# A change to a kernel

A Trainium2 kernel in Tile for eight cores. Each change is traced through the code before it is run; then its result is given, and at the end why.

## The inputs

From the reference program:

~~~python
D_MODEL = 1024
BATCH = 1
SEQ = 1024
DEPTH = 2
DEC_BATCH = 1
DEC_SEQ = 1024
PAST_LEN = 128
HEAD_DIM = 64
A_HEADS = 8
B_HEADS = 8
B_KV_HEADS = 2
A_WIDTH = A_HEADS * HEAD_DIM
B_WIDTH = B_HEADS * HEAD_DIM
B_KV_WIDTH = B_KV_HEADS * HEAD_DIM
MIX_WIDTH = A_WIDTH + B_WIDTH
ATTN_IN = 3 * A_WIDTH + B_WIDTH + 2 * B_KV_WIDTH + MIX_WIDTH
DILATED_PATTERNS = ((128, 1), (512, 4), (2048, 16))
ROPE_THETA = 500000.0
ROPE_DIM = HEAD_DIM // 4
AXIAL_THETA = 10000.0
GRID_W = 64
Q_BLOCK = 128
POOL_WINDOWS = (2, 4, 8, 16)
POOL_GROUPS = 4
POOL_WIDTH = D_MODEL
POOL_GROUP_DIM = POOL_WIDTH // POOL_GROUPS
NORM_EPS = 1e-6
NEG_INF = -1e30
kernel_name = 'hybrid_dilated_axial_pool_encoder'
_drawn_inputs = setup_float32
def setup_float32(seed: int = 0) -> dict:
    key = jax.random.key(0)
    ks = jax.random.split(key, 20)
    n_attn = (DEPTH + 1) // 2
    n_pool = DEPTH // 2
    f32 = jnp.float32
    nrm = lambda k, shp: jax.random.normal(k, shp, f32)
    return {
        'x_prompt': nrm(ks[0], (BATCH, SEQ, D_MODEL)),
        'x_sample': nrm(ks[1], (DEC_BATCH, DEC_SEQ, D_MODEL)),
        'c_prompt': nrm(ks[2], (BATCH, D_MODEL)),
        'c_sample': nrm(ks[3], (DEC_BATCH, D_MODEL)),
        'ada_w': nrm(ks[4], (DEPTH, D_MODEL, 3 * D_MODEL)) * (0.3 * D_MODEL ** -0.5),
        'ada_b': nrm(ks[5], (DEPTH, 3 * D_MODEL)) * 0.01,
        'pre_norm': 1.0 + 0.05 * nrm(ks[6], (DEPTH, D_MODEL)),
        'post_norm': 1.0 + 0.05 * nrm(ks[7], (DEPTH, D_MODEL)),
        'attn_w_in': nrm(ks[8], (n_attn, D_MODEL, ATTN_IN)) * D_MODEL ** -0.5,
        'attn_q_norm': 1.0 + 0.05 * nrm(ks[9], (n_attn, HEAD_DIM)),
        'attn_k_norm': 1.0 + 0.05 * nrm(ks[10], (n_attn, HEAD_DIM)),
        'attn_w_out': nrm(ks[11], (n_attn, MIX_WIDTH, D_MODEL)) * MIX_WIDTH ** -0.5,
        'pool_w_in': nrm(ks[12], (n_pool, D_MODEL, 2 * POOL_WIDTH)) * D_MODEL ** -0.5,
        'pool_w_grp': nrm(ks[13], (n_pool, POOL_GROUPS, POOL_GROUP_DIM, POOL_GROUP_DIM)) * POOL_GROUP_DIM ** -0.5,
        'pool_scale': 1.0 + 0.1 * nrm(ks[14], (n_pool, POOL_WIDTH)),
        'pool_w_out': nrm(ks[15], (n_pool, POOL_WIDTH, D_MODEL)) * POOL_WIDTH ** -0.5,
    }
def setup_float32(seed=0):
    import zlib
    import numpy as np
    out = dict(_drawn_inputs(seed))
    spreads = {}
    factors = {'ada_b': 3.244,
     'pre_norm': 3.012,
     'post_norm': 4.116,
     'attn_q_norm': 8.0,
     'attn_k_norm': 8.0,
     'pool_scale': 3.119}
    for name, (base, spread) in spreads.items():
        noise = np.random.default_rng([zlib.crc32(name.encode()), seed]).standard_normal(out[name].shape)
        drawn = base * np.exp(spread * noise) if base else spread * noise
        out[name] = __import__('jax').numpy.asarray(drawn.astype(out[name].dtype))
    for name, factor in factors.items():
        out[name] = (out[name] * factor).astype(out[name].dtype)
    return out
def setup_inputs():
    return {k: jnp.asarray(v).astype(jnp.bfloat16) for k, v in setup_float32(0).items()}
~~~

## The kernel

This version passes the check below.

~~~python
import contextlib
import numpy as np
import concourse.bass as bass
from concourse import mybir
from concourse.replica_groups import get_cc_xor_peer_info
F32 = mybir.dt.float32
BF = mybir.dt.bfloat16
H16 = mybir.dt.float16
ACT = mybir.ActivationFunctionType
ALU = mybir.AluOpType
AX = mybir.AxisListType
ET = mybir.EngineType
GROUPS = [list(range(8))]
MESH = ("core_a", "core_b", "hbm")
NT = 144
LNEXP = "natural_log_exp_and_others"
def input_shard_spec():
    return {"ada_w": (None, None, MESH), "ada_b": (None, MESH)}
def _bf(a):
    import ml_dtypes
    return np.ascontiguousarray(a.astype(ml_dtypes.bfloat16))
def _h(a):
    return np.ascontiguousarray(a.astype(np.float16))
def _tables():
    t = np.arange(1024, dtype=np.float64)
    T = {}
    inv = 500000.0 ** (-np.arange(0, 16, 2) / 16.0)
    ang = t[None, :] * inv[:, None]
    c = np.ones((64, 1024))
    s = np.zeros((64, 1024))
    c[0:8] = np.cos(ang)
    c[8:16] = np.cos(ang)
    s[0:8] = np.sin(ang)
    s[8:16] = -np.sin(ang)
    pa = np.zeros((128, 128))
    for h in (0, 64):
        for i in range(8):
            pa[h + i + 8, h + i] = 1
            pa[h + i, h + i + 8] = 1
    T["cA"] = _h(np.concatenate([c, c]))
    T["sA"] = _h(np.concatenate([s, s]))
    inv = 10000.0 ** (-np.arange(0, 32, 2) / 32.0)
    row = np.floor(t / 64)
    col = t % 64
    c = np.zeros((64, 1024))
    s = np.zeros((64, 1024))
    pb = np.zeros((64, 64))
    for o, pos in ((0, row), (32, col)):
        ang = pos[None, :] * inv[:, None]
        c[o:o + 16] = np.cos(ang)
        c[o + 16:o + 32] = np.cos(ang)
        s[o:o + 16] = -np.sin(ang)
        s[o + 16:o + 32] = np.sin(ang)
        for i in range(16):
            pb[o + i + 16, o + i] = 1
            pb[o + i, o + i + 16] = 1
    T["cB"] = _h(np.concatenate([c, c]))
    T["sB"] = _h(np.concatenate([s, s]))
    e64 = np.eye(64)
    z = np.zeros((64, 64))
    pbd = np.block([[pb, z], [z, pb]])
    dup_i = np.zeros((128, 128))
    dup_i[0:64] = np.concatenate([e64, e64], 1)
    dup_p = np.zeros((128, 128))
    dup_p[0:64] = np.concatenate([pb, pb], 1)
    on = np.kron(np.eye(2), np.ones((64, 64))) / 64.0
    ond = np.zeros((128, 128))
    ond[0:64] = 1 / 64.0
    ident = np.eye(128)
    onesH = np.zeros((128, 64))
    onesH[:, 0:16] = 1
    onesH[:, 48:64] = 1
    T["mh"] = _h(np.concatenate([ident, pa, pbd, dup_i, dup_p, on, ond, np.ones((128, 128)), onesH], 1))
    T["mb"] = _bf(np.concatenate([ident, ident * (-1.0 / 64)], 1))
    p = np.arange(128)[:, None]
    cc = np.arange(256)[None, :]
    nat = (cc - p >= 0) & (cc - p <= 128)
    NEG = -60000.0
    mult = []
    for b in range(2):
        d = 128 * b + p - cc
        mult.append((np.abs(d) <= 64).astype(int) + (d % 4 == 0))
    mult = np.stack(mult, 1)
    lg = np.where(mult == 0, NEG, np.where(mult == 2, np.log(2.0), 0.0))
    mx = np.where(mult == 0, NEG, 0.0)
    nm = np.where(nat, 0.0, NEG)
    T["mk"] = _h(np.concatenate([nm, lg.reshape(128, 512), mx.reshape(128, 512)], 1))
    T["mn"] = _bf(np.tile(np.where(nat, 3e38, 0.0), (1, 2)))
    pc = np.zeros((8, 128, 530))
    for r in range(8):
        tt = 128 * r + np.arange(128)
        for g, w in enumerate((1, 2, 4, 8)):
            cnt = np.clip(tt + w, 0, 1024) - np.clip(tt - w, 0, 1024)
            pc[r, :, 128 * g:128 * g + 128] = 1.0 / cnt
        m = np.ones(16)
        if r == 0:
            m[0:8] = 0
        if r == 7:
            m[8:16] = 0
        pc[r, :, 512:528] = m
        pc[r, :, 528] = 1.0 - r // 4
        pc[r, :, 529] = r // 4
    T["pc"] = _h(pc)
    return T
def kernel(tc, ins, outs):
    nc = tc.nc
    T = {k: nc.inline_tensor(v, name="tb_" + k) for k, v in _tables().items()}
    es = contextlib.ExitStack()
    with es:
        es.enter_context(nc.allow_non_contiguous_dma("small vectors"))
        es.enter_context(nc.allow_low_precision("fp16/bf16 operands"))
        es.enter_context(tc.manual_schedule(engines={ET.PE, ET.Activation, ET.DVE, ET.SP}))
        _body(tc, nc, T, ins, outs, es)
def _body(tc, nc, T, ins, outs, es):
    W = es.enter_context(tc.sbuf_pool(name="w", bufs=1))
    PS = es.enter_context(tc.psum_pool(name="ps", bufs=1))
    E = es.enter_context(tc.sbuf_pool(name="early", bufs=1))
    S1 = es.enter_context(tc.sbuf_pool(name="scr", bufs=2))
    mm, act, vec = nc.tensor.matmul, nc.scalar.activation, nc.vector
    def po(name):
        return [PS.tile([128, 512], F32, name=f"{name}_{hf}", tag="o", bufs=4) for hf in range(2)]
    def pst(name, shape=(128, 512), dt=F32):
        return PS.tile(list(shape), dt, name=name, tag="st", bufs=2)
    def pmx(name, shape=(128, 512), dt=F32):
        return PS.tile(list(shape), dt, name=name, tag="mx", bufs=2)
    QB, KV, QA, KA, VA, GA, GB = range(7)
    cT = W.tile([128, 2, 8], BF, name="cT")
    for q, k in enumerate(("c_prompt", "c_sample")):
        nc.sync.dma_start(out=cT[:, q, :], in_=ins[k][0].rearrange("(p k) -> p k", k=8))
    adaw = [E.tile([128, 8, 384], BF, name="adaw0", tag="big3"), W.tile([128, 8, 384], BF, name="adaw1", tag="aw")]
    nc.sync.dma_start(out=adaw[0][:], in_=ins["ada_w"][0].rearrange("(p k) n -> p k n", k=8))
    mh = W.tile([128, 8 * 128 + 64], H16, name="mh")
    mb = W.tile([128, 256], BF, name="mb")
    xb = E.tile([128, 8, 1024], BF, name="xb", tag="big0")
    win = W.tile([128, 8, 7, 128], BF, name="win")
    wsrc = ins["attn_w_in"][0].rearrange("(k p) n -> p k n", p=128)
    x0 = [W.tile([128, 1024], BF, name=f"x0_{s}") for s in range(2)]
    rope = W.tile([128, 4, 1024], H16, name="rope")
    adab = W.tile([128, 2, 3], BF, name="adab")
    vecs = W.tile([128, 5, 8], BF, name="vecs")
    gn = W.tile([128, 2], BF, name="gn")
    pc = W.tile([128, 530], H16, name="pc")
    VEC = (("pre_norm", 0), ("pre_norm", 1), ("post_norm", 0), ("post_norm", 1), ("pool_scale", 0))
    def lvec(eng, i):
        k, l = VEC[i]
        eng.dma_start(out=vecs[:, i, :], in_=ins[k][l].rearrange("(k p) -> p k", p=128))
    nc.scalar.dma_start(out=adab[:, 0, :], in_=ins["ada_b"][0].rearrange("(c p) -> p c", p=128))
    nc.scalar.dma_start(out=mh[:, 0:128], in_=T["mh"][:, 0:128])
    for arm in tc.SwitchCoreId([ET.SP], n=128):
        r = arm.logical % 8
        src = (ins["x_prompt"] if r < 4 else ins["x_sample"])[0].rearrange("(i p) n -> p i n", p=128)
        for q in range(4):
            nc.sync.dma_start(out=xb[:, 2 * q:2 * q + 2, :], in_=src[:, 2 * q:2 * q + 2, :])
        nc.sync.dma_start(out=pc[:, 512:530], in_=T["pc"][r, :, 512:530])
    lvec(nc.sync, 0)
    ident = mh[:, 0:128]
    permA, permB = mh[:, 128:256], mh[:, 256:384]
    onesB, ones = mh[:, 640:768], mh[:, 896:1024]
    identb, nident = mb[:, 0:128], mb[:, 128:256]
    small = W.tile([128, 64], F32, name="small")
    mhalf = small[:, 0:8]
    nc.gpsimd.memset(small[:, 0:8], -0.5)
    epst = small[:, 8:9]
    vec.memset(epst, 1e-6)
    A = es2 = None
    es2 = contextlib.ExitStack()
    A = es2.enter_context(tc.sbuf_pool(name="attn", bufs=1))
    S2 = es2.enter_context(tc.sbuf_pool(name="scr2", bufs=2))
    SP_ = es2.enter_context(tc.sbuf_pool(name="p", bufs=6))
    late = []
    def aug(nm, val, eng):
        t = A.tile([128, 1024], H16, name=nm)
        def f():
            eng.memset(t[64:128, :], 0.0)
            if val:
                eng.memset(t[64:65, :], val)
        if eng is vec:
            f()
        else:
            late.append(f)
        return t
    kBa = aug("kBa", 64.0, vec)
    qBa = [aug(f"qBa{h}", 0.0, vec) for h in range(2)]
    kAa = [aug(f"kAa{h}", 64.0, nc.gpsimd) for h in range(2)]
    qAa = [aug(f"qAa{h}", 0.0, nc.gpsimd) for h in range(2)]
    mzB = A.tile([128, 2, 8, 65], BF, name="mzB")
    nc.gpsimd.memset(mzB[:], 0.0)
    mzA = A.tile([128, 2, 16, 65], BF, name="mzA")
    mxp = A.tile([128, 2, 8, 2], F32, name="mxp")
    vnA = [A.tile([128, 8, 128], BF, name=f"vnA{h}") for h in range(2)]
    vcA = [A.tile([128, 8, 128], BF, name=f"vcA{h}") for h in range(2)]
    vB = [A.tile([128, 8, 128], BF, name=f"vB{h}") for h in range(2)]
    y = [A.tile([128, 8, 128], BF, name=f"y{g}") for g in range(2)]
    ya = [W.tile([128, 8, 128], BF, name=f"ya{g}") for g in range(2)]
    scs = W.tile([128, 2, 8], F32, name="scs")
    tnh = W.tile([128, 2, 8], F32, name="tnh")
    act(tnh[:], cT[:], ACT.Tanh, scale=0.5)
    nc.scalar.preload_act_table_set(LNEXP)
    vec.scalar_tensor_tensor(out=scs[:], in0=tnh[:], scalar=1.0, in1=cT[:], op0=ALU.add, op1=ALU.mult)
    scf = W.tile([128, 8, 2], H16, name="scf")
    vec.tensor_scalar(out=scf[:].rearrange("p k s -> p s k"), in0=scs[:], scalar1=0.5, scalar2=None, op0=ALU.mult)
    modl = [W.tile([128, 3, 2], F32, name=f"modl{l}") for l in range(2)]
    moda = [W.tile([128, 8, 3, 2], F32, name=f"moda{l}") for l in range(2)]
    def ada_mm(l, pm, ct):
        for k in range(8):
            mm(pm[:, ct, :], lhsT=adaw[l][:, k, 128 * ct:128 * ct + 128], rhs=scf[:, k, :], start=(k == 0), stop=(k == 7))
    def ada_send(l, pm):
        vec.tensor_tensor(out=modl[l][:], in0=pm[:], in1=adab[:, l, :].unsqueeze(2).to_broadcast([128, 3, 2]), op=ALU.add)
        if l == 0:
            vec.tensor_copy(win[:, 0:1, QB, 0:1].rearrange("p a b -> p (a b)"), modl[0][:, 0, 0:1])
        with tc.collective(replica_groups=GROUPS, shared_outs=[moda[l][:]], sems=1) as cc:
            inc = cc.remote_dma_broadcast_einops(moda[l][:], modl[l][:], remote_sem=cc.sems[0], repeat="R p c s -> S p R c s")
            cc.wait_inc(cc.sems[0], inc, acquire=[moda[l][:]])
    pm = pst("pm0", (128, 3, 2))
    for ct in range(3):
        ada_mm(0, pm, ct)
    ada_send(0, pm)
    for f in late:
        f()
    for arm in tc.SwitchCoreId([ET.SP], n=128):
        r = arm.logical % 8
        s, j = r // 4, r % 4
        def wl(ct, col, n=128, o=0):
            nc.sync.dma_start(out=win[:, :, ct, o:o + n], in_=wsrc[:, :, col:col + n])
        wl(QB, 1536 + 128 * j)
        wl(KV, 2048 + 64 * (j // 2), 64, 0)
        wl(KV, 2176 + 64 * (j // 2), 64, 64)
        nc.sync.dma_start(out=mh[:, 128:], in_=T["mh"][:, 128:])
        for o in (0, 64):
            nc.sync.dma_start(out=gn[o:o + 64, 0:1], in_=ins["attn_q_norm"][0].rearrange("(p o) -> p o", o=1))
        nc.sync.dma_start(out=gn[0:64, 1:2], in_=ins["attn_k_norm"][0].rearrange("(p o) -> p o", o=1))
        for i, k in enumerate(("cB", "sB")):
            nc.sync.dma_start(out=rope[:, i, :], in_=T[k][:])
        nc.sync.dma_start(out=mb[:], in_=T["mb"][:])
        wl(QA, 128 * j)
        wl(KA, 512 + 128 * j)
        for i, k in enumerate(("cA", "sA")):
            nc.sync.dma_start(out=rope[:, 2 + i, :], in_=T[k][:])
        wl(GB, 2304 + 512 + 128 * j)
        nc.sync.dma_start(out=adab[:, 1, :], in_=ins["ada_b"][1].rearrange("(c p) -> p c", p=128))
        nc.sync.dma_start(out=adaw[1][:], in_=ins["ada_w"][1].rearrange("(p k) n -> p k n", k=8))
        wl(VA, 1024 + 128 * j)
        wl(GA, 2304 + 128 * j)
        for q, xx in enumerate((ins["x_prompt"], ins["x_sample"])):
            nc.sync.dma_start(out=x0[q][:], in_=xx[0, 128 * r:128 * r + 128, :])
    for arm in tc.SwitchCoreId([ET.SP], n=128):
        nc.sync.dma_start(out=pc[:, 0:512], in_=T["pc"][arm.logical % 8, :, 0:512])
    mk = W.tile([128, 1280], H16, name="mk")
    nc.sync.dma_start(out=mk[:], in_=T["mk"][:])
    mn = W.tile([128, 512], BF, name="mn")
    nc.sync.dma_start(out=mn[:], in_=T["mn"][:])
    for i in range(1, 5):
        lvec(nc.sync, i)
    ssx = W.tile([128, 8], F32, name="ssx")
    rsx = W.tile([128, 8], F32, name="rsx")
    xn = E.tile([128, 8, 1024], H16, name="xn", tag="big1")
    hT = E.tile([128, 8, 1024], H16, name="hT", tag="big3")
    ph = [[PS.tile([128, 2, 512], H16, name=f"ph{hf}{kk}", tag=("o", ("st", "mx")[kk % 2])[hf], bufs=(4, 2)[hf]) for kk in range(4)] for hf in range(2)]
    def x_stats(q):
        i = 2 * q
        scr = S1.tile([128, 1024], BF, name="scr")
        act(scr[:], xb[:, i, :], ACT.Square, accum_out=ssx[:, i:i + 1])
        scr = S1.tile([128, 1024], BF, name="scr")
        vec.tensor_tensor_reduce(out=scr[:], in0=xb[:, i + 1, :], in1=xb[:, i + 1, :], op0=ALU.mult, op1=ALU.add, scale=1.0, scalar=0.0, accum_out=ssx[:, i + 1:i + 2])
        sl = slice(i, i + 2)
        act(rsx[:, sl], ssx[:, sl], ACT.Ln, scale=1.0 / 1024, bias=epst)
        act(rsx[:, sl], rsx[:, sl], ACT.Exp, scale=-0.5)
    def x_n(i):
        if i == 7:
            act(xn[:, i, :], xb[:, i, :], ACT.Copy, scale=rsx[:, i:i + 1])
        else:
            (nc.gpsimd if i in (1, 3) else vec).tensor_scalar(out=xn[:, i, :], in0=xb[:, i, :], scalar1=rsx[:, i:i + 1], scalar2=None, op0=ALU.mult)
    def x_tr(i):
        c = 128 * (i % 4)
        for k in range(8):
            nc.tensor.transpose(ph[i // 4][k // 2][:, k % 2, c:c + 128], xn[:, i, 128 * k:128 * k + 128], ident)
    a0 = W.tile([128, 8], F32, name="a0")
    m0v = moda[0][:].rearrange("p r c s -> p (r c) s")
    selF = W.tile([128, 2], F32, name="selF")
    gs = W.tile([128, 2], F32, name="gs")
    pk = W.tile([128, 4, 8], F32, name="pk")
    def pick_mod():
        vec.tensor_scalar(out=pk[:, 0:2, :], in0=m0v[:, 0:16, 0].rearrange("p (a k) -> p a k", a=2), scalar1=selF[:, 0:1], scalar2=None, op0=ALU.mult)
        vec.scalar_tensor_tensor(out=pk[:, 2:4, :], in0=m0v[:, 0:16, 1].rearrange("p (a k) -> p a k", a=2), scalar=selF[:, 1:2], in1=pk[:, 0:2, :], op0=ALU.mult, op1=ALU.add)
        vec.scalar_tensor_tensor(out=a0[:], in0=pk[:, 3, :], scalar=1.0, in1=vecs[:, 0, :], op0=ALU.add, op1=ALU.mult)
    sh0 = pk[:, 2, :]
    KORD = (0, 2, 1, 3, 4, 6, 5, 7)
    def h_half(hf, ks=KORD):
        sl = slice(512 * hf, 512 * hf + 512)
        for k in ks:
            src = ph[hf][k // 2][:, k % 2, :]
            if k % 4 < 2 or k == 7:
                vec.tensor_scalar(out=hT[:, k, sl], in0=src, scalar1=a0[:, k:k + 1], scalar2=sh0[:, k:k + 1], op0=ALU.mult, op1=ALU.add)
            else:
                act(hT[:, k, sl], src, ACT.Identity, scale=a0[:, k:k + 1], bias=sh0[:, k:k + 1])
    def proj_half(o, ct, hf):
        for k in KORD:
            mm(o[hf][:], lhsT=win[:, k, ct, :], rhs=hT[:, k, 512 * hf:512 * hf + 512], start=(k == KORD[0]), stop=(k == KORD[-1]))
    x_stats(0)
    x_stats(1)
    x_n(0)
    x_n(1)
    x_stats(2)
    x_n(2)
    x_n(3)
    x_stats(3)
    for i in (4, 5, 6, 7):
        x_n(i)
    for i in (0, 2, 1, 4, 5, 3, 6, 7):
        x_tr(i)
    vec.tensor_copy(selF[:], pc[:, 528:530])
    pick_mod()
    nc.gpsimd.memset(mzA[:], 0.0)
    for h in range(2):
        o1 = 64 * (1 - h)
        for t in (vB[h], vnA[h], vcA[h]):
            nc.gpsimd.memset(t[:, :, o1:o1 + 64], 1.0)
    hal = [W.tile([128, 2, 64], H16, name=f"hal{q}") for q in range(2)]
    for q in range(2):
        nc.gpsimd.memset(hal[q][:], 0.0)
    eb = [W.tile([128, 2, 64], H16, name=f"eb{q}") for q in range(2)]
    h_half(0)
    oqb, okv = po("pjQB"), po("pjKV")
    proj_half(oqb, QB, 0)
    h_half(1)
    vec.tensor_scalar(out=gs[:, 0:1], in0=gn[:, 0:1], scalar1=0.125, scalar2=None, op0=ALU.mult)
    vec.tensor_copy(gs[0:64, 1:2], gn[0:64, 1:2])
    proj_half(okv, KV, 0)
    pwsrc = ins["pool_w_in"][0].rearrange("(k p) n -> p k n", p=128)
    sqt = {nm: S1.tile([128, 1024], BF, name="sq" + nm, tag="scr") for nm in "qk"}
    rst = {nm: A.tile([128, 1024], H16, name="rs" + nm) for nm in "qk"}
    qg = A.tile([128, 1024], H16, name="qg", tag="base", bufs=2)
    kg = A.tile([128, 1024], H16, name="kg", tag="base", bufs=2)
    vTB = A.tile([128, 1024], BF, name="vTB")
    rt = {}
    def b_evac(nm, o, np_, hf):
        sl = slice(512 * hf, 512 * hf + 512)
        if nm == "q":
            vec.tensor_scalar(out=qg[:, sl], in0=o[hf][:], scalar1=gs[:, 0:1], scalar2=None, op0=ALU.mult)
        elif hf:
            vec.tensor_scalar(out=kg[0:64, sl], in0=o[hf][0:64, :], scalar1=gs[0:64, 1:2], scalar2=None, op0=ALU.mult)
        else:
            act(kg[0:64, sl], o[hf][0:64, :], ACT.Copy, scale=gs[0:64, 1:2])
        act(sqt[nm][0:np_, sl], o[hf][0:np_, :], ACT.Square)
        rt[nm, hf] = t2 = S2.tile([128, 512], H16, name="rt2", tag="rt2", bufs=3)
        nc.gpsimd.tensor_tensor(out=t2[0:np_, :], in0=(qg if nm == "q" else kg)[0:np_, sl], in1=rope[0:np_, 0, sl], op=ALU.mult)
    def b_mm(nm, np_, hf):
        sl = slice(512 * hf, 512 * hf + 512)
        pq = pmx(f"pq{nm}{hf}")
        mm(pq[0:np_, :], lhsT=onesB[0:np_, 0:np_], rhs=sqt[nm][0:np_, sl], start=True, stop=True)
        pp = pst(f"pp{nm}{hf}")
        base = qg if nm == "q" else kg
        mm(pp[0:np_, :], lhsT=permB[0:np_, 0:np_], rhs=base[0:np_, sl], start=True, stop=True)
        ln = S2.tile([128, 512], F32, name="ln", tag="f5", bufs=4)
        act(ln[0:np_, :], pq[0:np_, :], ACT.Ln, bias=epst[0:np_, :])
        act(rst[nm][0:np_, sl], ln[0:np_, :], ACT.Exp, scale=-0.5)
        t2 = rt[nm, hf]
        t1 = S2.tile([128, 512], H16, name="rt1")
        vec.tensor_tensor(out=t1[0:np_, :], in0=pp[0:np_, :], in1=rope[0:np_, 1, sl], op=ALU.mult)
        t3 = S2.tile([128, 512], H16, name="rt3")
        vec.tensor_tensor(out=t3[0:np_, :], in0=t1[0:np_, :], in1=t2[0:np_, :], op=ALU.add)
        for h, o in enumerate(qBa if nm == "q" else [kBa]):
            hs = slice(64 * h, 64 * h + 64)
            vec.tensor_tensor(out=o[0:64, sl], in0=t3[hs, :], in1=rst[nm][hs, sl], op=ALU.mult)
    b_evac("q", oqb, 128, 0)
    b_evac("k", okv, 64, 0)
    proj_half(oqb, QB, 1)
    b_mm("q", 128, 0)
    b_evac("q", oqb, 128, 1)
    proj_half(okv, KV, 1)
    b_evac("k", okv, 64, 1)
    b_mm("k", 64, 0)
    def smaxB(h, i, kh):
        ss = pmx(f"sb{h}{i}{kh}")
        mm(ss[:], lhsT=qBa[h][:, 128 * i:128 * i + 128], rhs=kBa[:, 512 * kh:512 * kh + 512], start=True, stop=True)
        vec.tensor_reduce(out=mxp[:, h, i, kh:kh + 1], in_=ss[:], axis=AX.X, op=ALU.max)
    def rowB(h):
        vec.tensor_tensor(out=mzB[:, h, :, 64], in0=mxp[:, h, :, 0], in1=mxp[:, h, :, 1], op=ALU.max)
        for hf in range(2):
            pr = pmx(f"prB{h}{hf}")
            for c in range(4):
                mm(pr[0:65, 128 * c:128 * c + 128], lhsT=mzB[:, h, 4 * hf + c, :], rhs=nident, start=True, stop=True)
            (nc.scalar.copy, vec.tensor_copy)[hf](qBa[h][64:65, 512 * hf:512 * hf + 512], pr[64:65, :])
    class Bg:
        def __init__(self):
            self.q, self.late = [], []
        def add(self, f):
            self.q.append(f)
        def at(self, d, f):
            self.late.append([d, f])
        def step(self, n=1):
            for _ in range(n):
                for e in list(self.late):
                    e[0] -= 1
                    if e[0] < 0:
                        self.late.remove(e)
                        e[1]()
                if self.q:
                    self.q.pop(0)()
        def drain(self):
            while self.q or self.late:
                self.step()
    bg = Bg()
    def add_proj(ct, nm, evac):
        cell = {}
        def piece(hf, k):
            def f():
                if "o" not in cell:
                    cell["o"] = po("pj" + nm)
                o = cell["o"]
                mm(o[hf][:], lhsT=win[:, k, ct, :], rhs=hT[:, k, 512 * hf:512 * hf + 512], start=(k == 0), stop=(k == 7))
                if k == 7:
                    evac(o, hf)
            return f
        for hf in range(2):
            for k in range(8):
                bg.add(piece(hf, k))
    def evacA(nm, augs, scale):
        base = A.tile([128, 1024], H16, name=nm + "0", tag="base", bufs=2)
        def f(o, hf):
            sl = slice(512 * hf, 512 * hf + 512)
            if scale == 1.0:
                nc.scalar.copy(base[:, sl], o[hf][:])
            else:
                nc.scalar.mul(base[:, sl], o[hf][:], scale)
            t1 = S2.tile([128, 512], H16, name="rt1")
            bg.at(2, lambda: vec.tensor_tensor(out=t1[:], in0=base[:, sl], in1=rope[:, 3, sl], op=ALU.mult))
            t2 = S2.tile([128, 512], H16, name="rt2", tag="rt2", bufs=3)
            nc.gpsimd.tensor_tensor(out=t2[:], in0=base[:, sl], in1=rope[:, 2, sl], op=ALU.mult)
            cell = {}
            def r1():
                cell["pp"] = pp = pst(f"pp{nm}{hf}")
                mm(pp[:], lhsT=permA, rhs=t1[:], start=True, stop=False)
                mm(pp[:], lhsT=ident, rhs=t2[:], start=False, stop=True)
            def r2():
                for h in range(2):
                    nc.scalar.copy(augs[h][0:64, sl], cell["pp"][64 * h:64 * h + 64, :])
            bg.at(8, r1)
            bg.at(9, r2)
        return f
    sg = [None, None]
    def evac_gate(g, nm):
        sg[g] = A.tile([128, 1024], BF, name="sg" + nm)
        th = S1.tile([128, 1024], BF, name="th", tag="scr")
        def f(o, hf):
            sl = slice(512 * hf, 512 * hf + 512)
            act(th[:, sl], o[hf][:], ACT.Tanh, scale=0.5)
            bg.at(4, lambda: vec.scalar_tensor_tensor(out=sg[g][:, sl], in0=th[:, sl], scalar=1.0, in1=o[hf][:], op0=ALU.add, op1=ALU.mult))
        return f
    nrm = {}
    def normalise(o, h, g):
        vs, ds = slice(64 * h, 64 * h + 64), slice(64 * (1 - h), 64 * (1 - h) + 64)
        sls = [slice(512 * hf, 512 * hf + 512) for hf in range(2)]
        def tl(nm, hf):
            if (nm, g, hf) not in nrm:
                nrm[nm, g, hf] = S2.tile([128, 512], F32 if nm == "l" else BF, name="n" + nm, tag="f5" if nm == "l" else "r" + nm, bufs=4 if nm == "l" else 2)
            return nrm[nm, g, hf]
        def ln(hf):
            act(tl("l", hf)[vs, :], o[hf][ds, :], ACT.Ln)
        def ex(hf):
            act(tl("d", hf)[:], tl("l", hf)[:], ACT.Exp, scale=-1.0)
        def og(hf):
            vec.scalar_tensor_tensor(out=tl("g", hf)[vs, :], in0=o[hf][vs, :], scalar=0.5, in1=sg[g][vs, sls[hf]], op0=ALU.mult, op1=ALU.mult)
        def fin_(hf):
            vec.tensor_tensor(out=y[g][:, 4 * hf:4 * hf + 4, :].rearrange("p s t -> p (s t)"), in0=tl("g", hf)[:], in1=tl("d", hf)[:], op=ALU.mult)
        own = [lambda: (ln(0), og(1)), lambda: (ln(1), og(0))]
        return own if h == 0 else own + [lambda: (ex(0), fin_(0)), lambda: (ex(1), fin_(1))]
    def exchange(g):
        with tc.collective(replica_groups=GROUPS, shared_outs=[ya[g][:]], sems=1) as cc:
            inc = cc.remote_dma_broadcast_einops(ya[g][:], y[g][:], remote_sem=cc.sems[0], rearrange="R p S t -> S p R t")
            cc.wait_inc(cc.sems[0], inc, acquire=[ya[g][:]])
    def attnB(h, o):
        pend = None
        for k in range(8):
            for hf in range(2):
                st = pst(f"stB{h}{k}{hf}")
                mm(st[:], lhsT=kBa[:, 128 * k:128 * k + 128], rhs=qBa[h][:, 512 * hf:512 * hf + 512], start=True, stop=True)
                p = SP_.tile([128, 512], BF, name="pB")
                act(p[:], st[:], ACT.Exp)
                yield
                if pend:
                    pend()
                def pend(p=p, k=k, hf=hf):
                    mm(o[hf][:], lhsT=vB[h][:, k, :], rhs=p[:], start=(k == 0), stop=(k == 7))
        yield
        pend()
    maskN = mk[:, 0:256]
    maskL = mk[:, 256:768].rearrange("p (b c) -> p b c", b=2)
    maskX = mk[:, 768:1280].rearrange("p (b c) -> p b c", b=2)
    qc = [qAa[h][:].rearrange("p (t r) -> p r t", r=4) for h in range(2)]
    kc = [kAa[h][:].rearrange("p (t r) -> p r t", r=4) for h in range(2)]
    def nat_range(i):
        lo = max(128 * i - 64, 0)
        hi = min(128 * i + 192, 1024)
        return lo, hi, lo - (128 * i - 64)
    def smaxA(h, u):
        ss = pmx(f"sa{u}{h}", (128, 2, 256))
        todo = []
        for q in range(2):
            idx = 2 * u + q
            if idx < 8:
                lo, hi, o = nat_range(idx)
                n = hi - lo
                l, rr, msk = qAa[h][:, 128 * idx:128 * idx + 128], kAa[h][:, lo:hi], maskN[:, o:o + n]
            else:
                r, b = (idx - 8) // 2, (idx - 8) % 2
                n = 256
                l, rr, msk = qc[h][:, r, 128 * b:128 * b + 128], kc[h][:, r, :], maskX[:, b, :]
            mm(ss[:, q, 0:n], lhsT=l, rhs=rr, start=True, stop=True)
            todo.append((q, n, msk, idx))
        for q, n, msk, idx in todo:
            sc = S2.tile([128, 256], BF, name="sascr")
            vec.tensor_tensor_reduce(out=sc[:, 0:n], in0=ss[:, q, 0:n], in1=msk, op0=ALU.add, op1=ALU.max,
                                     scale=1.0, scalar=-1e30, accum_out=mzA[:, h, idx, 64:65])
    def rowA(h, hf):
        sl = slice(512 * hf, 512 * hf + 512)
        pn = pmx(f"prN{h}{hf}")
        for c in range(4):
            mm(pn[0:65, 128 * c:128 * c + 128], lhsT=mzA[:, h, 4 * hf + c, :], rhs=nident, start=True, stop=True)
        tn = S2.tile([65, 512], F32, name="tn", tag="f5", bufs=4)
        nc.scalar.copy(tn[64:65, :], pn[64:65, :])
        pq = pmx(f"prC{h}{hf}", (128, 128, 4))
        for r in range(4):
            mm(pq[0:65, :, r], lhsT=mzA[:, h, 8 + 2 * r + hf, :], rhs=nident, start=True, stop=True)
        vec.tensor_tensor(out=qAa[h][64:65, sl], in0=tn[64:65, :], in1=pq[64:65].rearrange("p a b -> p (a b)"), op=ALU.min)
    firstA = {}
    def sA(h, u):
        st = (pst, pmx)[u % 2](f"stA{h}{u}", (128, 2, 256))
        for q in range(2):
            if u < 4:
                i = 2 * u + q
                lo, hi, c0 = nat_range(i)
                n = hi - lo
                mm(st[:, q, c0:c0 + n], lhsT=kAa[h][:, 128 * i:128 * i + 128], rhs=qAa[h][:, lo:hi], start=True, stop=True)
            else:
                r, b = u - 4, q
                mm(st[:, q, :], lhsT=ident, rhs=maskL[:, b, :], start=True, stop=False, skip_group_check=True)
                mm(st[:, q, :], lhsT=kc[h][:, r, 128 * b:128 * b + 128], rhs=qc[h][:, r, :], start=False, stop=True, skip_group_check=True)
        p = SP_.tile([128, 2, 256], BF, name="pB")
        lo_ = 64 if u == 0 else 0
        hi_ = 448 if u == 3 else 512
        pf, sf = p[:].rearrange("p a b -> p (a b)"), st[:].rearrange("p a b -> p (a b)")
        act(pf[:, lo_:hi_], sf[:, lo_:hi_], ACT.Exp)
        if u < 4:
            vec.tensor_tensor(out=pf[:, lo_:hi_], in0=pf[:, lo_:hi_], in1=mn[:, lo_:hi_], op=ALU.min)
        def pv(ob, lhsT, rhs, bank):
            mm(ob, lhsT=lhsT, rhs=rhs, start=(h, bank) not in firstA, stop=True, skip_group_check=True)
            firstA[h, bank] = 1
        def pvs():
            o = oA[h]
            oc = [o[hf][:].rearrange("p (t r) -> p r t", r=4) for hf in range(2)]
            for q in range(2):
                if u < 4:
                    i = 2 * u + q
                    lo, hi, c0 = nat_range(i)
                    for bank in range(2):
                        a, b = max(lo, 512 * bank), min(hi, 512 * bank + 512)
                        if a < b:
                            pv(o[bank][:, a - 512 * bank:b - 512 * bank], vnA[h][:, i, :], p[:, q, c0 + a - lo:c0 + b - lo], bank)
                else:
                    r = u - 4
                    for bank in range(2):
                        pv(oc[bank][:, r, :], vcA[h][:, 2 * r + q, :], p[:, q, 128 * bank:128 * bank + 128], bank)
        return pvs
    add_proj(QA, "QA", evacA("qa", qAa, 0.125))
    add_proj(KA, "KA", evacA("ka", kAa, 1.0))
    add_proj(GB, "GB", evac_gate(1, "b"))
    bg.step(6)
    b_mm("q", 128, 1)
    bg.step(2)
    b_mm("k", 64, 1)
    for hf in range(2):
        nc.scalar.copy(vTB[64:128, 512 * hf:512 * hf + 512], okv[hf][64:128, :])
    bg.step(4)
    pwout = E.tile([128, 8, 1024], BF, name="pwout", tag="big0")
    nc.sync.dma_start(out=pwout[:], in_=ins["pool_w_out"][0].rearrange("(k p) n -> p k n", p=128))
    pwinu = E.tile([128, 8, 1024], BF, name="pwinu", tag="big1")
    nc.sync.dma_start(out=pwinu[:], in_=pwsrc[:, :, 0:1024])
    pwing = E.tile([128, 8, 1024], BF, name="pwing", tag="big2")
    nc.sync.dma_start(out=pwing[:], in_=pwsrc[:, :, 1024:2048])
    order = [(i, 0) for i in range(4)] + [(i, 1) for i in range(4)] + [(i, kh) for i in range(4, 8) for kh in range(2)]
    for i, kh in order:
        smaxB(0, i, kh)
        bg.step(2)
    pvb = pst("pvb", (128, 8, 64), BF)
    for i in range(8):
        nc.tensor.transpose(pvb[:, i, :], vTB[64:128, 128 * i:128 * i + 128], identb[64:128, 64:128])
    rowB(0)
    for h in range(2):
        nc.scalar.copy(vB[h][:, :, 64 * h:64 * h + 64], pvb[:])
    pm1 = pst("pm1", (128, 3, 2))
    for ct in range(3):
        ada_mm(1, pm1, ct)
    ada_send(1, pm1)
    wgrp = W.tile([128, 4, 2, 256], BF, name="wgrp", tag="aw")
    nc.sync.dma_start(out=wgrp[:], in_=ins["pool_w_grp"][0].rearrange("g (k p) n -> p g k n", p=128))
    bg.drain()
    G = W.tile([128, 2, 2, 8], H16, name="G")
    a1 = W.tile([128, 2, 8], F32, name="a1")
    s1 = W.tile([128, 2, 8], F32, name="s1")
    psc = W.tile([128, 8], F32, name="psc")
    Gb = W.tile([128, 4, 1024], H16, name="Gb")
    DR = es.enter_context(tc.tile_pool(name="dram", bufs=1, space=bass.MemoryType.DRAM))
    def mod_vectors():
        mv = [moda[l][:].rearrange("p r c s -> p (r c) s") for l in range(2)]
        for s in range(2):
            for l in range(2):
                vec.tensor_tensor(out=G[:, l, s, :], in0=mv[l][:, 16:24, s], in1=vecs[:, 2 + l, :], op=ALU.mult)
            vec.tensor_copy(s1[:, s, :], mv[1][:, 0:8, s])
            vec.scalar_tensor_tensor(out=a1[:, s, :], in0=mv[1][:, 8:16, s], scalar=1.0, in1=vecs[:, 1, :], op0=ALU.add, op1=ALU.mult)
        vec.tensor_scalar(out=psc[:], in0=vecs[:, 4, :], scalar1=0.5, scalar2=None, op0=ALU.mult)
    def mod_rows():
        pg = pmx("pg", (32, 128), H16)
        nc.tensor.transpose(pg[:], G[:].rearrange("p l s k -> p (l s k)"), ident)
        gt = W.tile([32, 128], H16, name="gt")
        vec.tensor_copy(gt[:], pg[:])
        gd = DR.tile([32, 128], H16, name="gd")
        nc.sync.dma_start(out=gd[:], in_=gt[:])
        nc.sync.dma_start(out=Gb[:].rearrange("p q n -> p (q n)"), in_=gd[:].rearrange("q p -> (q p)").partition_broadcast(128))
    vTA = A.tile([128, 1024], BF, name="vTA")
    add_proj(GA, "GA", evac_gate(0, "a"))
    def vA_tiles(nm, dst, src):
        pv = pmx("pv" + nm, (128, 8, 128), BF)
        for i in range(8):
            nc.tensor.transpose(pv[:, i, :], src(i), identb)
        for h in range(2):
            vec.tensor_copy(dst[h][:, :, 64 * h:64 * h + 64], pv[:, :, 64 * h:64 * h + 64])
    vTAc = vTA[:].rearrange("p (t r) -> p r t", r=4)
    oB = [None, None]
    oB[0] = po("oB0")
    gB = [attnB(0, oB[0]), None]
    for n, _ in enumerate(gB[0]):
        if n == 16:
            oB[1] = po("oB1")
            gB[1] = attnB(1, oB[1])
            next(gB[1])
        for i in range(16 * n // 14, 16 * (n + 1) // 14):
            if i < 16:
                smaxB(1, i // 2, i % 2)
        if n == 14:
            rowB(1)
        if n == 6:
            mod_vectors()
        if n == 8:
            mod_rows()
        bg.step(2 if n < 4 else 1)
        if n < 16 and n % 2:
            smaxA(0, n // 2)
        if n == 14:
            nc.scalar.preload_act_table_set(LNEXP)
    bg.drain()
    n0 = normalise(oB[0], 0, 1)
    add_proj(VA, "VA", lambda o, hf: nc.scalar.copy(vTA[:, 512 * hf:512 * hf + 512], o[hf][:]))
    for n, _ in enumerate(gB[1]):
        if n < 8:
            smaxA(1, n)
        if 1 <= n < 3:
            n0[n - 1]()
        if n >= 3:
            bg.step(2)
        if 8 <= n < 12:
            rowA((n - 8) // 2, n % 2)
        if n == 12:
            vA_tiles("n", vnA, lambda i: vTA[:, 128 * i:128 * i + 128])
        if n == 14:
            vA_tiles("c", vcA, lambda i: vTAc[:, i // 2, 128 * (i % 2):128 * (i % 2) + 128])
    bg.drain()
    wout = E.tile([128, 8, 1024], BF, name="wout", tag="big3")
    nc.sync.dma_start(out=wout[:], in_=ins["attn_w_out"][0].rearrange("(k p) n -> p k n", p=128))
    oA = [po("oA0"), None]
    n1 = normalise(oB[1], 1, 1)
    nA = normalise(oA[0], 0, 0)
    pend = []
    for i in range(16 + 3):
        if i < 16:
            pend.append(sA(i // 8, i % 8))
        if i < 4:
            n1[i]()
        if i == 4:
            exchange(1)
        if i == 10:
            oA[1] = po("oA1")
        if i in (12, 14):
            nA[(i - 12) // 2]()
        if i >= 3:
            pend[i - 3]()
    for f in normalise(oA[1], 1, 0):
        f()
    exchange(0)
    es2.close()
    S2 = es.enter_context(tc.sbuf_pool(name="scr3", bufs=2))
    R = es.enter_context(tc.sbuf_pool(name="rows", bufs=1))
    m0 = [po("m0_0"), [pmx(f"m0_1{hf}") for hf in range(2)]]
    def m0_half(g, s):
        for hf in range(2):
            for jj in range(4):
                mm(m0[s][hf][:], lhsT=ya[g][:, 4 * s + jj, :], rhs=wout[:, 4 * g + jj, 512 * hf:512 * hf + 512],
                   start=(g == 1 and jj == 0), stop=(g == 0 and jj == 3))
    for g in (1, 0):
        for s in range(2):
            m0_half(g, s)
    HALF = (slice(0, 512), slice(512, 1024))
    finr = {(s, hf, far): R.tile([128, 3 + far, 512], BF, name=f"fin{s}{hf}{far}") for s in range(2) for hf in range(2) for far in range(2)}
    cc = es.enter_context(tc.collective(replica_groups=GROUPS, shared_outs=[h[:] for h in hal] + [t[:] for t in finr.values()], sems=11))
    sm = W.tile([128, 4, 8], F32, name="sm")
    hT1 = [R.tile([128, 8, NT], H16, name=f"hT1_{s}") for s in range(2)]
    x1 = [R.tile([128, 1024], BF, name=f"x1_{s}") for s in range(2)]
    fo = [R.tile([128, 1024], BF, name=f"fo_{s}") for s in range(2)]
    mg = [R.tile([128, 512], F32, name=f"mg{s}") for s in range(2)]
    tt = [R.tile([128, 512], H16, name=f"tt{s}") for s in range(2)]
    dgt = [R.tile([128, 128], BF, name=f"dgt{s}") for s in range(2)]
    class Resid:
        def __init__(self, m, row, q, res, out):
            self.m, self.a, self.q, self.res, self.out, self.s = m, sm[:, row, :], q, res, out, row % 2
        def sq(self, hf):
            scr = S1.tile([128, 1024], BF, name="scr")
            act(scr[:, 0:512], self.m[hf][:], ACT.Square, scale=1.0 / 32, accum_out=self.a[:, hf:hf + 1])
            if hf == 0:
                self.eps()
        def sq2(self, hf):
            scr = S1.tile([128, 1024], BF, name="scr")
            act(scr[:, 0:512], self.out[:, HALF[hf]], ACT.Square, scale=1.0 / 32, accum_out=self.a[:, 4 + hf:5 + hf])
            if hf == 0:
                self.eps(4)
        def rs(self, o=0):
            d = self.a[:, o + 2:o + 3]
            act(d, self.a[:, o + 1:o + 2], ACT.Ln, bias=self.a[:, o + 3:o + 4])
            act(d, d, ACT.Exp, scale=-0.5)
        def eps(self, o=0):
            nc.gpsimd.tensor_scalar(out=self.a[:, o + 3:o + 4], in0=self.a[:, o:o + 1], scalar1=1e-6, scalar2=None, op0=ALU.add)
        def mg(self):
            vec.tensor_tensor(out=mg[self.s][:], in0=self.m[0][:], in1=Gb[:, self.q, 0:512], op=ALU.mult)
        def tt(self):
            act(tt[self.s][:], self.m[1][:], ACT.Copy, scale=self.a[:, 2:3])
        def x0(self):
            vec.scalar_tensor_tensor(out=self.out[:, HALF[0]], in0=mg[self.s][:], scalar=self.a[:, 2:3], in1=self.res[:, HALF[0]], op0=ALU.mult, op1=ALU.add)
        def x1(self):
            b = HALF[1]
            vec.tensor_tensor(out=self.out[:, b], in0=tt[self.s][:], in1=Gb[:, self.q, b], op=ALU.mult)
            vec.tensor_tensor(out=self.out[:, b], in0=self.out[:, b], in1=self.res[:, b], op=ALU.add)
        def dg(self):
            vec.tensor_scalar(out=dgt[self.s][:], in0=identb, scalar1=self.a[:, 6:7], scalar2=None, op0=ALU.mult)
    pt1 = {}
    def s_tr(t):
        pt1[t] = [(pst, pmx)[t](f"pt1{t}{e}", (128, 4, 128)) for e in range(2)]
        for k in range(8):
            mm(pt1[t][k % 2][:, k // 2, :], lhsT=x1[t][:, 128 * k:128 * k + 128], rhs=dgt[t][:], start=True, stop=True)
    def s_ev(t):
        for k in range(8):
            if k % 2:
                vec.tensor_scalar(out=hT1[t][:, k, 8:136], in0=pt1[t][1][:, k // 2, :], scalar1=a1[:, t, k:k + 1], scalar2=s1[:, t, k:k + 1], op0=ALU.mult, op1=ALU.add)
            else:
                act(hT1[t][:, k, 8:136], pt1[t][0][:, k // 2, :], ACT.Identity, scale=a1[:, t, k:k + 1], bias=s1[:, t, k:k + 1])
    def v8(ap):
        return ap.rearrange("p (k t) -> p k t", k=8)
    def s_edge(t):
        vec.tensor_copy(v8(eb[t][:, 0, :]), hT1[t][:, :, 8:16])
        vec.tensor_copy(v8(eb[t][:, 1, :]), hT1[t][:, :, 128:136])
    def halo(t):
        for arm in tc.SwitchCoreId([ET.Pool], n=128):
            r = arm.logical % 8
            n = 0
            for e, q in ((0, r - 1), (1, r + 1)):
                if 0 <= q < 8:
                    peer = get_cc_xor_peer_info(arm.logical, r ^ q)
                    cc.remote_dma(hal[t][:, 1 - e, :], eb[t][:, e, :], remote_sem=cc.sems[t], pid=peer.peer_pid,
                                  routing_id=peer.peer_routing_id, dma_engine_mask=peer.peer_dma_mask)
                    n += get_cc_xor_peer_info(arm.logical - r + q, r ^ q).peer_dma_mask.bit_count()
            cc.wait_inc(cc.sems[t], n, acquire=[hal[t][:]])
    def halo_copy(t):
        vec.tensor_copy(hT1[t][:, :, 0:8], v8(hal[t][:, 0, :]))
        vec.tensor_copy(hT1[t][:, :, 136:144], v8(hal[t][:, 1, :]))
    invc = pc[:, 0:512].rearrange("p (g t) -> p g t", g=4)
    sgp, u_, pl_, om_, y1_, m1_ = {}, {}, {}, {}, {}, {}
    og_ = {}
    def gate(s, cs):
        if s not in og_:
            og_[s] = po(f"og{s}")
        for c in cs:
            for k in range(8):
                mm(og_[s][c // 4][:, 128 * (c % 4):128 * (c % 4) + 128], lhsT=pwing[:, k, 128 * c:128 * c + 128], rhs=hT1[s][:, k, 8:136], start=(k == 0), stop=(k == 7))
    def gate_act(s):
        og = og_[s]
        th = S2.tile([128, 1024], BF, name="th")
        sgp[s] = R.tile([128, 8, 128], BF, name=f"sgp{s}")
        for hf in range(2):
            sl = slice(512 * hf, 512 * hf + 512)
            act(th[:, sl], og[hf][:], ACT.Tanh, scale=0.5)
            vec.scalar_tensor_tensor(out=sgp[s][:, 4 * hf:4 * hf + 4, :].rearrange("p a b -> p (a b)"), in0=th[:, sl], scalar=1.0, in1=og[hf][:], op0=ALU.add, op1=ALU.mult)
        nc.gpsimd.tensor_tensor(out=sgp[s][:], in0=sgp[s][:], in1=psc[:].unsqueeze(2).to_broadcast([128, 8, 128]), op=ALU.mult)
    for q in range(2):
        u_[q] = R.tile([128, 8, NT], H16, name=f"u{q}")
        pl_[q] = R.tile([128, 8, 128], H16, name=f"pl{q}")
        y1_[q] = R.tile([128, 8, 128], BF, name=f"y1{q}")
    def u_mm(s, g):
        pu = (pst, pmx)[g % 2](f"pu{s}{g}", (128, 2, NT))
        for c in range(2):
            for k in range(8):
                mm(pu[:, c, :], lhsT=pwinu[:, k, 256 * g + 128 * c:256 * g + 128 * c + 128], rhs=hT1[s][:, k, :], start=(k == 0), stop=(k == 7))
        nc.scalar.copy(u_[s][:, 2 * g:2 * g + 2, :], pu[:])
    def pool(s, g):
        c = slice(2 * g, 2 * g + 2)
        u = w = u_[s][:, c, :]
        for i, (lo, hi, d) in enumerate(((1, 144, 1), (2, 143, 2), (4, 141, 4), (8, 136, 8))[:g + 1]):
            n = S2.tile([128, 2, NT], H16, name=f"win{i}")
            h = d // 2
            a, b = (lo - 1, lo) if i == 0 else (lo - h, lo + h)
            vec.tensor_tensor(out=n[:, :, lo:hi], in0=w[:, :, a:a + hi - lo], in1=w[:, :, b:b + hi - lo], op=ALU.add)
            w = n
        pl = pl_[s][:, c, :]
        vec.tensor_tensor(out=pl, in0=w[:, :, 8:136], in1=invc[:, g:g + 1, :].to_broadcast([128, 2, 128]), op=ALU.mult)
        vec.tensor_tensor(out=pl, in0=pl, in1=u[:, :, 8:136], op=ALU.subtract)
    om_g = {}
    def grp(s, gs_):
        if s not in om_g:
            om_g[s] = po(f"om{s}")
        for g in gs_:
            for d in range(2):
                for c in range(2):
                    o = 256 * (g % 2) + 128 * d
                    mm(om_g[s][g // 2][:, o:o + 128], lhsT=wgrp[:, g, c, 128 * d:128 * d + 128], rhs=pl_[s][:, 2 * g + c, :], start=(c == 0), stop=(c == 1))
    def y1f(s, hf):
        sl = slice(4 * hf, 4 * hf + 4)
        vec.tensor_tensor(out=y1_[s][:, sl, :].rearrange("p a b -> p (a b)"), in0=om_g[s][hf][:],
                          in1=sgp[s][:, sl, :].rearrange("p a b -> p (a b)"), op=ALU.mult)
    def m1(s, qs, hfs=(0, 1)):
        if s not in m1_:
            m1_[s] = [pst("m1_1a"), pmx("m1_1b")] if s else po("m1_0")
        m = m1_[s]
        for q in qs:
            for hf in hfs:
                for kt in range(4 * q, 4 * q + 4):
                    mm(m[hf][:], lhsT=y1_[s][:, kt, :], rhs=pwout[:, kt, HALF[hf]], start=(kt == 4), stop=(kt == 3))
    def send(s, hf):
        for arm in tc.SwitchCoreId([ET.Pool], n=128):
            r = arm.logical % 8
            if r:
                far = int(r >= 4)
                peer = get_cc_xor_peer_info(arm.logical, r)
                cc.remote_dma(finr[s, hf, far][:, r - 4 * far - (1 - far), :], fo[s][:, HALF[hf]], remote_sem=cc.sems[2 + 4 * s + 2 * hf + far],
                              local_sem=cc.sems[10], pid=peer.peer_pid, routing_id=peer.peer_routing_id, dma_engine_mask=peer.peer_dma_mask)
            else:
                for far, ranks in enumerate((range(1, 4), range(4, 8))):
                    n = sum(get_cc_xor_peer_info(arm.logical + q, q).peer_dma_mask.bit_count() for q in ranks)
                    cc.wait_inc(cc.sems[2 + 4 * s + 2 * hf + far], n, acquire=[finr[s, hf, far][:]])
    def store(s):
        dst = outs[s][0].rearrange("(r p) n -> p r n", p=128)
        for arm in tc.SwitchCoreId([ET.SP], n=128):
            r = arm.logical % 8
            nc.sync.dma_start(out=dst[:, r, :], in_=fo[s][:])
            if r == 0:
                for hf in range(2):
                    for far in range(2):
                        nc.sync.dma_start(out=dst[:, 1 + 3 * far:4 + 4 * far, HALF[hf]], in_=finr[s, hf, far][:])
    def sent():
        for arm in tc.SwitchCoreId([ET.Pool], n=128):
            r = arm.logical % 8
            if r:
                n = 4 * get_cc_xor_peer_info(arm.logical, r).peer_dma_mask.bit_count()
                cc.wait_inc(cc.sems[10], n, acquire_for_writing=[fo[0][:], fo[1][:]], block_collective=True)
    def final(s):
        z = Resid(m1_[s], 2 + s, 2 + s, x1[s], fo[s])
        z.sq(0)
        z.mg()
        yield
        z.sq(1)
        z.rs()
        z.tt()
        z.x0()
        send(s, 0)
        yield
        z.x1()
        send(s, 1)
        store(s)
    P, S = (Resid(m0[t], t, t, (x0[0], x0[1])[t], x1[t]) for t in range(2))
    P.sq(0)
    P.mg()
    P.sq(1)
    P.rs()
    P.tt()
    P.x0()
    P.x1()
    S.sq(0)
    P.sq2(0)
    P.sq2(1)
    S.mg()
    P.rs(4)
    P.dg()
    s_tr(0)
    S.sq(1)
    s_ev(0)
    s_edge(0)
    halo(0)
    S.rs()
    S.tt()
    S.x0()
    S.x1()
    S.sq2(0)
    S.sq2(1)
    gate(0, range(5))
    S.rs(4)
    nc.scalar.preload_act_table_set("exp_and_others")
    S.dg()
    halo_copy(0)
    s_tr(1)
    s_ev(1)
    s_edge(1)
    halo(1)
    gate(0, range(5, 8))
    gate_act(0)
    for g in (3, 2):
        u_mm(0, g)
        pool(0, g)
    halo_copy(1)
    for g in (1, 0):
        u_mm(0, g)
        pool(0, g)
    gate(1, range(8))
    gate_act(1)
    nc.scalar.preload_act_table_set(LNEXP)
    grp(0, (3, 2, 1, 0))
    y1f(0, 1)
    y1f(0, 0)
    for g in (3, 2):
        u_mm(1, g)
        pool(1, g)
    m1(0, (1, 0))
    f0 = final(0)
    grp(1, (3, 2))
    next(f0)
    y1f(1, 1)
    next(f0)
    next(f0, None)
    u_mm(1, 1)
    pool(1, 1)
    u_mm(1, 0)
    pool(1, 0)
    m1(1, (1,), (0,))
    grp(1, (1, 0))
    y1f(1, 0)
    m1(1, (1,), (1,))
    m1(1, (0,))
    for _ in final(1):
        pass
    sent()
~~~

## The check

Each version is built for the chip and then run in the instruction-level simulator with its race detector on. The run must end, and the outputs must be finite and agree with the reference within bounds. A version can fail by a data race, a semaphore race, a deadlock, NaN or inf, wrong values, a read of memory that it has not written, or a refusal by the build. The simulator fills memory that was never written with NaN and refuses most reads of bytes that still belong to an earlier tile. Tile gives a tile its slot at its first write; tiles of one tag take their slots in the order in which the code first writes them, while other ready work may be reordered; a deadlock over slots is found when the kernel is built.

## Change 1, to the kernel above

~~~diff
--- before.py
+++ after.py
@@ -166,7 +166,7 @@
     es2 = contextlib.ExitStack()
     A = es2.enter_context(tc.sbuf_pool(name="attn", bufs=1))
     S2 = es2.enter_context(tc.sbuf_pool(name="scr2", bufs=2))
-    SP_ = es2.enter_context(tc.sbuf_pool(name="p", bufs=6))
+    SP_ = es2.enter_context(tc.sbuf_pool(name="p", bufs=8))
     late = []
     def aug(nm, val, eng):
         t = A.tile([128, 1024], H16, name=nm)
@@ -644,46 +644,51 @@
         if n == 8:
             mod_rows()
         bg.step(2 if n < 4 else 1)
-        if n < 16 and n % 2:
+        if n < 10 and n % 2:
             smaxA(0, n // 2)
-        if n == 14:
+        if n == 12:
             nc.scalar.preload_act_table_set(LNEXP)
     bg.drain()
     n0 = normalise(oB[0], 0, 1)
     add_proj(VA, "VA", lambda o, hf: nc.scalar.copy(vTA[:, 512 * hf:512 * hf + 512], o[hf][:]))
+    oA, pend = [None, None], []
+    def stepA():
+        i = len(pend)
+        if i == 0:
+            oA[0] = po("oA0")
+        pend.append(sA(i // 8, i % 8) if i < 16 else None)
+        if i >= 3:
+            pend[i - 3]()
     for n, _ in enumerate(gB[1]):
-        if n < 8:
-            smaxA(1, n)
+        if n < 11:
+            smaxA(*((0, 5 + n) if n < 3 else (1, n - 3)))
         if 1 <= n < 3:
             n0[n - 1]()
         if n >= 3:
             bg.step(2)
-        if 8 <= n < 12:
-            rowA((n - 8) // 2, n % 2)
-        if n == 12:
+        if n in (4, 5, 12, 13):
+            rowA(n // 12, n % 4 if n < 12 else n - 12)
+        if n == 11:
             vA_tiles("n", vnA, lambda i: vTA[:, 128 * i:128 * i + 128])
-        if n == 14:
+        if n == 13:
             vA_tiles("c", vcA, lambda i: vTAc[:, i // 2, 128 * (i % 2):128 * (i % 2) + 128])
+        if n >= 12:
+            stepA()
     bg.drain()
     wout = E.tile([128, 8, 1024], BF, name="wout", tag="big3")
     nc.sync.dma_start(out=wout[:], in_=ins["attn_w_out"][0].rearrange("(k p) n -> p k n", p=128))
-    oA = [po("oA0"), None]
     n1 = normalise(oB[1], 1, 1)
     nA = normalise(oA[0], 0, 0)
-    pend = []
-    for i in range(16 + 3):
-        if i < 16:
-            pend.append(sA(i // 8, i % 8))
-        if i < 4:
-            n1[i]()
-        if i == 4:
+    for i in range(len(pend), 16 + 3):
+        if i < 8:
+            n1[i - 4]()
+        if i == 8:
             exchange(1)
         if i == 10:
             oA[1] = po("oA1")
         if i in (12, 14):
             nA[(i - 12) // 2]()
-        if i >= 3:
-            pend[i - 3]()
+        stepA()
     for f in normalise(oA[1], 1, 0):
         f()
     exchange(0)
~~~

### Trace

1. Hunks in order.
   - `SP_` goes from 6 to 8 slots of tag `pB`, each [128,512] bf16 or [128,2,256] bf16, 1024 B.
   - In the `gB[0]` loop, `smaxA(0, n // 2)` now stops at n < 10, and `preload_act_table_set(LNEXP)` moves from n = 14 to n = 12.
   - `oA`, `pend` and `stepA` are created before the `gB[1]` loop. `oA[0]` takes PSUM tag "o".
   - In the `gB[1]` loop, the `smaxA`, `rowA` and `vA_tiles` indices move, and `stepA()` runs from n = 12. Tags touched by these calls are mx, st, sascr, pB, f5 and o.
   - The tail loop starts at `len(pend)`; `n1` and `exchange(1)` shift by four.

2. Space, since a pool grows by 2048 B. Bytes per partition, small tiles rounded up to 32 B:
   - W: aw 6144, mh 2176, mb 512, win 14336, x0 4096, rope 8192, pc 1088, small 256, ya 4096, mk 2560, mn 1024, hal and eb 1024, Gb 8192, gt 256, moda 384, other small tiles about 1056. Total about 55392.
   - E: four tags of 16384, 65536. S1: 4096.
   - A: augmented q/k 14336, mzB 2080, mzA 4160, mxp 128, three v pairs 12288, y 4096, rst 4096, base 4096, vTB 2048, sg 4096, vTA 2048. Total 53472.
   - S2: rt2 3072, f5 8192, rt1 2048, rt3 2048, rd 2048, rg 2048, sascr 1024. Total 20480.
   - SP_: 8192.
   - The sum is 207168. The Trainium skill's SBUF page gives about 208 KiB usable after the descriptor scratch, about 212,800. About 5.5 KiB remains.

3. Does every `smaxA` still run once? `gB[0]` gives n = 1,3,5,7,9, hence (0,0)..(0,4). `attnB` yields 17 times. `gB[0]` is enumerated n = 0..16; `next(gB[1])` consumes one yield, so the second loop has n = 0..15. There n = 0,1,2 gives (0,5),(0,6),(0,7), and n = 3..10 gives (1,0)..(1,7). All 16 are covered.

4. Is `mzA` complete before `rowA` reads it? n = 4 gives `rowA(0, 0)` (4//12 = 0, 4%4 = 0), n = 5 gives `rowA(0, 1)`, n = 12 gives `rowA(1, 0)`, n = 13 gives `rowA(1, 1)`. `rowA(0,0)` reads idx 0..3 and 8,10,12,14; idx 14 comes from `smaxA(0,7)` at n = 2. For h = 1 the last, `smaxA(1,7)`, is at n = 10. Conversely, row 64 of `qAa[h]` must still be zero during `smaxA`: its write in `rowA(0,·)` follows all h = 0 maxima, and likewise for h = 1.

5. Is `qAa[0]` final when `sA(0,0)` reads it? `stepA` first runs at n = 12, and row 64 was written at n = 4 and 5. `sA(1,0)` runs at i = 8 in the tail, after n = 13. Tile derives the waits from these accesses.

6. Is `vTA` complete at n = 11? `add_proj(VA)` queues 16 pieces and `bg.step(2)` starts at n = 3: n = 3 runs pieces 0 and 1, n = 6 runs 6 and 7 with the first evacuation, n = 10 runs 14 and 15 with the second. So the transposes at n = 11 follow both copies. `vnA` is ready before the first product at n = 15, and `vcA`, written at n = 13, is first read by `pend[4]` at i = 7.

7. `stepA` trips. n = 12: i = 0, `po("oA0")`, `sA(0,0)`. n = 13 and 14: i = 1, 2. n = 15: i = 3, `sA(0,3)`, then `pend[0]()`. The tail starts at i = 4 with `sA(0,4)` and `pend[1]()`; i = 16 appends None and runs `pend[13]`; i = 18 runs `pend[15]`. None is never called. The `pend` in `attnB` is that function's own local.

8. Can tag "o" with four slots deadlock? oB0 is last read by `n0[1]` at n = 2, so pjVA can write its two slots from n = 3. oB1 keeps the other two. oA0 is first written at n = 15, needing pjVA's slots, whose readers were issued at n = 6 and n = 10. oA1 is first written by `pend[8]` at i = 11; oB1's readers, `n1[0]` and `n1[1]`, are issued at i = 4 and 5. oA0's last write is `pend[7]` at i = 10, before `nA` at i = 12. No slot needs a later reader.

9. oB1's last product is issued when the generator resumes after n = 15, that is after oA0's first write but before n1 reads oB1 at i = 4. The two sit in different banks, so oA0's start flag clears nothing of oB1's; the PSUM page limits that clear to the written bank and quadrants.

10. Tag `pB`: around the overlap the order is B13, A0, B14, A1, B15, A2, A3, then A4. `pend[0]` is issued before A4 is written, and afterwards about four A tiles are live. Eight slots cover this. For tile A0, exp writes columns 64..511 and products read from column 64. For u = 3 they read to 256 + 192 = 448, the `hi_` bound. Fresh slots therefore expose no unwritten columns.

11. Tags mx and st: `smaxA`, `rowA`, `vA_tiles` and `sA` each issue their readers inside the same call, so every older tile's readers precede the next writer in the manual orders. In `rowA`, `pn` and `pq` take both slots; the copy of `pn` precedes the minimum that reads `pq`.

12. Tag f5: two `nl` tiles live from n = 1, 2 until `n1[2]` and `n1[3]` at i = 6 and 7, with four `tn` tiles in between. The first-write order nl, nl, tn×4 matches the old code, and each `tn` dies in its call, so two free slots suffice. `nl` for g = 0 starts at i = 12, after i = 7. The two rg tiles of g = 1 likewise end at i = 6 and 7.

13. Does the earlier table load precede a Tanh? GA pieces: two per trip for n = 0..3 give eight, then one per trip, so piece 15 and the last Tanh fall at n = 11. The preload at n = 12 follows. Later functions are Exp, Ln and copies; the ScalarE page says the named set holds both exp and ln.

14. `exchange(1)` at i = 8 follows `n1[3]` at i = 7, so all of `y[1]` is written. `exchange(0)` stays last, and the `wout` load still follows the final reads of `hT` at n = 10.

15. Every moved read has its writer earlier and every slot its release earlier. The riskiest new access is the oA0 write at n = 15 while oB1 is open; the pjVA copies by n = 10 close it. The forecast is a pass, with slight doubt left for the space total.

Verdict before the run: it passes the check (chance of passing: 94 in 100).

### Result

The version passed the check.

## Why change 1 passed

A near version read memory that it had not written, or went out of bounds:

~~~text
concourse.bass_interp.WorkerFailure: Worker process crashed during simulation: 1 (exit code 1), 2 (exit code 1), 3 (exit code 1), 4 (exit code 1), 5 (exit code 1), 6 (exit code 1), 7 (exit code 1), 8 (exit code 1)
Worker 1 raised RuntimeError: Attempt to read data for sbuf tensor nl_4423 (id: 156) accessed memory that's partially uninitialized
(The other workers' errors are in this exception's `raised`, and on stderr.)
~~~

From that version to this one:

~~~diff
--- before.py
+++ after.py
@@ -681,7 +681,7 @@
     nA = normalise(oA[0], 0, 0)
     for i in range(len(pend), 16 + 3):
-        if i < 9:
-            n1[i - 5]()
-        if i == 9:
+        if i < 8:
+            n1[i - 4]()
+        if i == 8:
             exchange(1)
         if i == 10:
~~~

The weakest place is `n1[i - 4]()`, a list index that must start at 0. The loop starts at `len(pend)`. `gB[1]` has 17 yields, one consumed by `next(gB[1])`, so n = 0..15. `if n >= 12:` then calls `stepA()` four times, and `len(pend)` is 4. Trips i = 4..7 run `n1[0]` to `n1[3]`, and `exchange(1)` follows at i = 8.

The near version has `n1[i - 5]()`, so i = 4 calls `n1[-1]`, which Python takes as the last entry, `(ex(1), fin_(1))`. `ex` reads `tl("l", hf)[:]`, all 128 partitions. By then head 0's `ln` has written only partitions 0 to 63 of that tile; head 1's `ln(1)` fills 64 to 127 of it only in `n1[1]`. The message names an `nl` tile as "partially uninitialized"; by the printed order it is the hf = 1 tile read by `ex(1)`, the only `nl` tile read before both its halves are written.

The deciding rule comes from code and message together: both `ln` halves must be written before `ex` reads the whole tile. Tile orders conflicting accesses as written in the code; it cannot supply a write that comes later. What the near version would do on a chip is not run.

The trace in hindsight. The forecast was right. Step 7 decided it, with `i` = 4 at the start of the tail, and steps 8, 12 and 14 use the resulting order: `n1[0]` and `n1[1]` at i = 4 and 5, `n1[3]` at i = 7, `exchange(1)` at i = 8. The trace never asked what a wrong offset would read; step 15 named the oA0 write as riskiest, while the near run broke on the `nl` tiles.

Recounting the 207168 bytes, the 17 yields, the `smaxA` and `rowA` indices and the piece trips agrees. Step 13's list of later functions holds only up to `exchange(0)`: after it `Resid` uses Square, `s_ev` uses Identity, and `gate_act` uses Tanh behind its own preload; the change moves none of these. 

The pass settles the doubt about the space total, and the build met no slot deadlock and the simulator no unwritten read in this version.

To carry over. When a loop's start moves to a computed length, evaluate the first index of every list called inside it: a Python index of -1 silently runs the last closure, here one that reads a tile whose other half is still unwritten.
